# A change to a kernel

A Trainium2 kernel in Tile for eight cores. Each change is traced through the code before it is run; then its result is given, and at the end why.

## The inputs

From the reference program:

~~~python
D_MODEL = 2048
BATCH = 1
SEQ = 256
DEPTH = 2
GRID_W = 64
CTX_LEN = 256
ROT_DIM = 64
ROPE_THETA = 10000.0
EPS = 1e-6
BLOCK_Q = 128
MLA_HEADS = 6
MLA_NOPE = 128
MLA_ROPE = ROT_DIM
MLA_V = 128
MLA_Q_RANK = 512
MLA_KV_RANK = 256
NA_HEADS = 5
NA_DIM = 128
WIN_H = 8
WIN_W = 16
DIFF_HEADS = 5
DIFF_QK = ROT_DIM
DIFF_V = 2 * DIFF_QK
MLA_W = MLA_HEADS * MLA_V
NA_W = NA_HEADS * NA_DIM
DIFF_W = DIFF_HEADS * DIFF_V
MIX = MLA_W + NA_W + DIFF_W
IN_SIZES = (MLA_Q_RANK, MLA_KV_RANK, MLA_ROPE,
            NA_W, NA_W, NA_W,
            DIFF_HEADS * 2 * DIFF_QK, DIFF_HEADS * 2 * DIFF_QK, DIFF_W,
            MIX)
IN_WIDTH = int(sum(IN_SIZES))
IN_SPLITS = tuple(int(s) for s in np.cumsum(IN_SIZES)[:-1])
kernel_name = 'hybrid_mla_natten_diff_dit'
_drawn_inputs = setup_float32
def setup_float32(seed: int = 0) -> dict:
    key = jax.random.key(0)
    ks = jax.random.split(key, 20)
    def nrm(k, shape, s):
        return jax.random.normal(k, shape, jnp.float32) * s
    L, D = DEPTH, D_MODEL
    return {
        'x': nrm(ks[0], (BATCH, SEQ, D), 1.0),
        'c': nrm(ks[1], (BATCH, D), 1.0),
        'ctx': nrm(ks[2], (BATCH, CTX_LEN, D), 1.0),
        'c_ctx': nrm(ks[3], (D,), 1.0),
        'w_ada': nrm(ks[4], (L, D, 3 * D), 0.5 * D ** -0.5),
        'b_ada': nrm(ks[5], (L, 3 * D), 0.01),
        'norm_pre': 1.0 + nrm(ks[6], (L, D), 0.02),
        'norm_post': 1.0 + nrm(ks[7], (L, D), 0.02),
        'w_in': nrm(ks[8], (L, D, IN_WIDTH), D ** -0.5),
        'mla_q_norm': 1.0 + nrm(ks[9], (L, MLA_Q_RANK), 0.02),
        'mla_kv_norm': 1.0 + nrm(ks[10], (L, MLA_KV_RANK), 0.02),
        'w_uq': nrm(ks[11], (L, MLA_Q_RANK, MLA_HEADS * (MLA_NOPE + MLA_ROPE)), MLA_Q_RANK ** -0.5),
        'w_ukv': nrm(ks[12], (L, MLA_KV_RANK, MLA_HEADS * (MLA_NOPE + MLA_V)), MLA_KV_RANK ** -0.5),
        'na_rpb': nrm(ks[13], (L, NA_HEADS, 2 * WIN_H - 1, 2 * WIN_W - 1), 0.1),
        'diff_lq1': nrm(ks[14], (L, DIFF_QK), 0.1),
        'diff_lk1': nrm(ks[15], (L, DIFF_QK), 0.1),
        'diff_lq2': nrm(ks[16], (L, DIFF_QK), 0.1),
        'diff_lk2': nrm(ks[17], (L, DIFF_QK), 0.1),
        'diff_subln': 1.0 + nrm(ks[18], (L, DIFF_V), 0.02),
        'w_out': nrm(ks[19], (L, MIX, D), MIX ** -0.5),
    }
def setup_float32(seed=0):
    import zlib
    import numpy as np
    out = dict(_drawn_inputs(seed))
    spreads = {}
    factors = {'norm_pre': 4.555,
     'norm_post': 6.424,
     'mla_q_norm': 8.0,
     'mla_kv_norm': 8.0,
     'na_rpb': 8.0,
     'diff_subln': 7.524}
    for name, (base, spread) in spreads.items():
        noise = np.random.default_rng([zlib.crc32(name.encode()), seed]).standard_normal(out[name].shape)
        drawn = base * np.exp(spread * noise) if base else spread * noise
        out[name] = __import__('jax').numpy.asarray(drawn.astype(out[name].dtype))
    for name, factor in factors.items():
        out[name] = (out[name] * factor).astype(out[name].dtype)
    return out
def setup_inputs():
    return {k: jnp.asarray(v).astype(jnp.bfloat16) for k, v in setup_float32(0).items()}
~~~

## The kernel

This version passes the check below. Parts that the changes do not touch are left out, as marked.

~~~python
import math
import numpy as np
import concourse.bass as bass
from concourse import mybir
F32 = mybir.dt.float32
F32R = mybir.dt.float32r
F16 = mybir.dt.float16
BF = mybir.dt.bfloat16
AF = mybir.ActivationFunctionType
ALU = mybir.AluOpType
AX = mybir.AxisListType
GROUP = [list(range(8))]
# ... lines 13 to 46 left out
def kernel(tc, ins, outs):
# ... lines 48 to 52 left out
    pid = nc.partition_id()
    spid = apid = gpid = pid
    from contextlib import ExitStack
    with ExitStack() as es:
        P = es.enter_context(tc.sbuf_pool(name="persist", bufs=1))
# ... lines 58 to 60 left out
        psT = es.enter_context(tc.psum_pool(name="psT", bufs=1))
        psO = es.enter_context(tc.psum_pool(name="psO", bufs=1))
        psM = es.enter_context(tc.psum_pool(name="psM", bufs=1))
        def pt(shape, dt, name):
            return P.tile(shape, dt, name=name, tag=name)
        def tt(shape, dt, name, bufs=None, tag=None):
            return T.tile(shape, dt, name=name, tag=tag or name) if bufs is None else T.tile(shape, dt, name=name, tag=tag or name, bufs=bufs)
        def gather1(dst, src, pattern):
            with tc.collective(replica_groups=GROUP, shared_outs=[dst], sems=1) as cc:
                (recv,) = cc.sems
                inc = cc.remote_dma_broadcast_einops(dst, src, remote_sem=recv, repeat=pattern)
                cc.wait_inc(recv, inc, acquire=[dst])
        open_block = []
        class Block:
            def __init__(self, outs_, n):
                self.cm = tc.collective(replica_groups=GROUP, shared_outs=outs_, sems=n)
            def __enter__(self):
                self.cc = self.cm.__enter__()
                self.left = list(self.cc.sems)
                open_block.append(self)
            def __exit__(self, *a):
                open_block.pop()
                return self.cm.__exit__(*a)
        def gather(dst, src, pattern):
            if not open_block:
                gather1(dst, src, pattern)
                return
            b = open_block[-1]
            recv = b.left.pop(0)
            inc = b.cc.remote_dma_broadcast_einops(dst, src, remote_sem=recv, repeat=pattern)
            b.cc.wait_inc(recv, inc, acquire=[dst])
        ET = mybir.EngineType
        startup = tc.manual_schedule(engines={ET.PE, ET.Activation, ET.DVE, ET.Pool, ET.SP})
        startup.__enter__()
        con = pt([128, 896], BF, "con")
        identB, flipB = con[:, 0:128], con[:, 128:256]
# ... lines 97 to 99 left out
        vr2 = pt([14, 128], BF, "vr2")
        xf = [P.tile([128, 2, 2048], BF, name=f"xf{h}", tag=("wo1", "Wa1")[h]) for h in range(2)]
        xr = [tt([128, 2, 256], BF, f"xr{h}", tag=("psq1", "psq2")[h]) for h in range(2)]
        trig = pt([128, 512], F32, "trig")
        cosT, sinT = trig[:, 0:256], trig[:, 256:512]
        lv = tt([1, 4, 2, 64], BF, "lv", tag="q1")
        nc.scalar.dma_start(out=ct[:, 0, :], in_=ins["c"][0].rearrange("(p k) -> p k", p=128))
        nc.scalar.dma_start(out=ct[:, 1, :], in_=ins["c_ctx"].rearrange("(p k) -> p k", p=128))
        nc.scalar.dma_start(out=con[:, 0:384], in_=table[:, 0:384])
        nc.scalar.dma_start(out=vr[0:4, :], in_=ins["norm_pre"].rearrange("l (t p) -> (l t) p", p=128))
        nc.scalar.preload_act_table_set("natural_log_exp_and_others")
        nc.gpsimd.dma_start(out=vr[4:8, :], in_=ins["norm_post"].rearrange("l (t p) -> (l t) p", p=128))
        for t in range(2):
            nc.gpsimd.dma_start(
                out=vr[8 + t : 20 : 2, :],
                in_=ins["b_ada"].rearrange("l (a r t p) -> (l a) r t p", a=3, r=8, t=2)[:, bass.ds(pid, 1), t, :].rearrange("a o p -> (a o) p"),
            )
# ... lines 117 to 123 stand in the diff
            nc.gpsimd.dma_start(out=vr2[10:14, :], in_=ins["mla_kv_norm"].rearrange("l (t p) -> (l t) p", p=128))
            nc.gpsimd.dma_start(out=trig[:], in_=table2[:, :])
            for i, nm in enumerate(("diff_lq1", "diff_lk1", "diff_lq2", "diff_lk2")):
                nc.gpsimd.dma_start(out=lv[:, i, :, :], in_=ins[nm].rearrange("(o l) d -> o l d", o=1))
        isB = pid // 5
        headA = pid - isB * pid
        pairB = isB * pid - isB * 5
        rpd = nc.dram_tensor("rpd", [2, 465], BF, kind="Internal")
        hid = nc.s_assert_within(headA, 0, 4, skip_runtime_bounds_check_because="pid below 5, else 0")
# ... lines 133 to 136 left out
        def bias_loads():
            nc.sync.dma_start(out=con[:, 384:896], in_=table[:, 384:896])
            for l in range(2):
                for qr in range(4):
                    src = bass.AP(tensor=rpd, offset=l * 465 + (7 - qr) * 31 - 48, ap=[[1, 64], [31, 4], [1, 64]])
                    p0 = (qr % 2) * 64
                    nc.sync.dma_start(out=bg[p0 : p0 + 64, l * 2 + qr // 2, :].rearrange("p (a b) -> p a b", a=4), in_=src)
        def bias_make():
            nc.gpsimd.tensor_tensor(out=bg[:], in0=bg[:], in1=mask01.unsqueeze(1).broadcast_to([128, 4, 256]), op=ALU.mult)
# ... lines 146 to 152 stand in the diff
        uq = [None, None]
        ukv = [None, None]
        chain = []
        def wload(out, in_, depth=2):
            d = nc.sync.dma_start(out=out, in_=in_)
            if len(chain) >= depth:
                tc.add_manual_dep(d.ins, chain[-depth].ins.name, mybir.DependencyInfo(mybir.DependencyClass.Sync, mybir.DependencyReason.DATA), reason="few weight loads in flight")
            chain.append(d)
        def load_ada(l, a, tile):
            wload(
                out=tile[:, :, a * 256 : a * 256 + 256],
# ... lines 164 to 181 stand in the diff
                off = off + pairB * 256
            lo_, hi_ = min(a_, b_), max(a_ + 512, b_ + 512)
            wcopy(l, i_ * 128, nc.s_assert_within(off, lo_, min(hi_, 6592), skip_runtime_bounds_check_because="column offset of the core's own block"), 128)
        upb = (pt([128, 4, 384], BF, "uqb"), pt([128, 2, 512], BF, "ukvb"))
        def cast_up(l):
# ... lines 187 to 202 stand in the diff
                wo[1] = pt([128, 16, 256], BF, "wo1")
            wload(out=wo[l][:, 0:10:2, :], in_=w[l, 768:1408, :].rearrange("(r p) c -> p r c", p=128))
            wload(out=wo[l][:, 1:10:2, :], in_=w[l, 1408:2048, :].rearrange("(r p) c -> p r c", p=128))
            wload(out=wo[l][:, 10:16, :], in_=w[l, 0:768, :].rearrange("(r p) c -> p r c", p=128))
        load_ada(0, 1, wa[0])
        load_ada(0, 0, wa[0])
        load_x(0)
# ... lines 210 to 237 stand in the diff
        cf = pt([128, 16, 2], F32, "cf")
        nc.vector.tensor_copy(cf[:].rearrange("p k j -> p j k"), ct[:])
        def sigmoid(out, src, tmp):
            nc.scalar.activation(tmp, src, AF.Exp, scale=-1.0)
            nc.vector.tensor_scalar(out=tmp, in0=tmp, scalar1=1e18, scalar2=None, op0=ALU.min)
            nc.scalar.activation(tmp, tmp, AF.Ln, bias=1.0)
            nc.scalar.activation(out, tmp, AF.Exp, scale=-1.0)
        sgc = pt([128, 16, 2], F32, "sgc")
        ctmp = pt([128, 16, 2], F32, "ctmp")
        sigmoid(sgc[:], cf[:], ctmp[:])
        nc.vector.tensor_tensor(out=sgc[:], in0=sgc[:], in1=cf[:], op=ALU.mult)
# ... lines 249 to 254 stand in the diff
        nc.vector.tensor_copy(pv[:], pv_ps[:])
        adares = {nm: pt([128, n, 2, 2], F32, f"ada{nm}") for nm, n in (("0a", 2), ("0g", 1), ("1a", 2), ("1g", 1))}
        adaraw = {nm: pt([128, n * 2, 4], F32, f"adaraw{nm}") for nm, n in (("0a", 2), ("0g", 1), ("1a", 2), ("1g", 1))}
        gn = [pt([128, 2, 2], F32, f"gn{l}") for l in range(2)]
        m1 = pt([128, 2, 2], F32, "m1")
        def ada(l, parts, w, nm):
            n = len(parts)
            pa = psM.tile([128, n * 2, 4], F32, name="pa", tag="m")
            for i, a in enumerate(parts):
# ... lines 264 to 272 left out
            for i, a in enumerate(parts):
                for t in range(2):
                    col = 8 + l * 6 + a * 2 + t
                    nc.vector.tensor_scalar(out=res[:, i, t, :], in0=res[:, i, t, :], scalar1=pv[:, col : col + 1], scalar2=None, op0=ALU.add)
            return res
        def modcols(l, res, m):
            for t in range(2):
                nc.vector.tensor_scalar(out=m[:, t, :], in0=res[:, 0, t, :], scalar1=1.0, scalar2=pv[:, l * 2 + t : l * 2 + t + 1], op0=ALU.add, op1=ALU.mult)
        def gatecols(l, res, gi, g):
            for t in range(2):
# ... lines 283 to 320 stand in the diff
                if c % 2:
# ... lines 322 to 335 stand in the diff
            for i in range(4):
                nc.vector.tensor_scalar(out=ssd[:, i, :], in0=identB, scalar1=ssq[:, i : i + 1], scalar2=None, op0=ALU.mult)
            st0b = psM.tile([128, 512], F32, name="st0b", tag="m")
# ... lines 339 to 372 stand in the diff
        yT = [pt([128, 512], F16, f"yT{h}") for h in range(2)]
        def send_h(hf, xn, m, sh):
            ho = tt([128, 2, 256], F16, "ho", tag="dt")
            j = 1 - hf
            nc.scalar.activation(ho[:, 0, :], xn[:, 0, :], AF.Identity, scale=m[:, 0, j : j + 1], bias=sh[:, 0, j : j + 1])
            nc.vector.tensor_scalar(out=ho[:, 1, :], in0=xn[:, 1, :], scalar1=m[:, 1, j : j + 1], scalar2=sh[:, 1, j : j + 1], op0=ALU.mult, op1=ALU.add)
            gather(hT[hf][:], ho[:].rearrange("p t r -> p (t r)"), "R p f -> S p R f")
        kT = pt([128, 2, 512], F32R, "kT")
        kR = pt([128, 512], F32R, "kR")
        Vt = pt([128, 4, 256], F16, "Vt")
        qn = [pt([128, 2, 256], F32R, f"qn{h}") for h in range(2)]
        sg = [pt([128, 2, 256], F16, f"sg{h}") for h in range(2)]
        def projT(l, hf, c0):
            ps = psA.tile([128, 256], F32, name="pj", tag="pj")
            wt, d0 = wcols(l, c0)
            for k in range(16):
                m_ = 64 if c0 == KR0 else 128
                nc.tensor.matmul(ps[0:m_, :], wt[:, k, d0 : d0 + m_], hT[hf][:, k // 2, (k % 2) * 256 : (k % 2) * 256 + 256], start=k == 0, stop=k == 15)
            return ps
        lat = {}
        def lat_tile(l, hf):
            if l == 0:
                lat[l, hf] = P.tile([128, 8, 512], F16, name=f"lat0{hf}", tag=("wo1", "Wa1")[hf])
# ... lines 396 to 407 stand in the diff
            gather(dst if l else dst[:], lo[:], "R p f -> S p R f")
        def rope(src_ps, scale, outs_, src_sb=None):
            if src_sb is None:
                qs = tt([128, 256], F32R, "ropeq")
                nc.scalar.activation(qs[:], src_ps, AF.Copy, scale=scale)
            else:
                qs = src_sb
            rp = psO.tile([128, 256], F32, name="rp", tag="o")
            nc.tensor.matmul(rp[:], rotR[:], qs[:] if src_sb is None else qs, start=True, stop=True)
            t1 = tt([128, 256], F32, "ropet1")
            nc.gpsimd.tensor_tensor(out=t1[:], in0=(qs[:] if src_sb is None else qs).bitcast(F32), in1=cosT, op=ALU.mult)
# ... lines 419 to 425 left out
        def silu_g(l, hf, j, c0):
            ps = projT(l, hf, c0)
            e = tt([128, 256], F32, "sge")
            s = tt([128, 256], F32, "sgs")
            sigmoid(s[:], ps[:], e[:])
            nc.vector.tensor_tensor(out=sg[hf][:, j, :], in0=ps[:], in1=s[:], op=ALU.mult)
# ... lines 432 to 440 left out
        def transP(pn, n, PT, qt):
            tp = psT.tile([128, 4, 128], F16, name="ptp", tag="t")
# ... lines 443 to 451 left out
        def attend1(hf, j, scores, nm, pre=None):
            n = 256 if hf == 0 else 512
            PT = tt([128, 4, 256], F16, "PT", bufs=2)
            for qt in range(2):
                S = psS.tile([128, 512], F32, name="S", tag="S")
# ... lines 457 to 465 left out
        def na_attend(l, hf, pre=None):
            def scores(S, n, qt):
                q = qn[hf][:, 0, qt * 128 : qt * 128 + 128]
                nc.tensor.matmul(S[:, 0:n], q, kT[:, 0, 0:n], start=True, stop=hf == 0)
                if hf == 1:
                    nc.tensor.matmul(S[:, 256:512], flipB, brev[:, l * 2 + qt, :], start=False, stop=True)
            attend1(hf, 0, scores, "n", pre)
        def mla_attend(hf, j, pre=None):
            def scores(S, n, qt):
                nc.tensor.matmul(S[:, 0:n], qn[hf][:, j, qt * 128 : qt * 128 + 128], kT[:, j, 0:n], start=True, stop=False)
                nc.tensor.matmul(S[:, 0:n], qm[hf][:, j, qt * 128 : qt * 128 + 128], kR[:, 0:n], start=False, stop=True)
            attend1(hf, j, scores, "m", pre)
        def diff_attend(l, hf, pre=None):
            n = 256 if hf == 0 else 512
            PT = tt([128, 4, 256], F16, "PT", bufs=2)
            for qt in range(2):
                pr = []
                for j in range(2):
                    S = psS.tile([128, 512], F32, name="S", tag="S")
# ... lines 485 to 519 left out
        def mla_kv(l, hf):
            ck = latnorm(l, lat[l, hf][:, 7, :], 10 + 2 * l, 2, "k")
            for j in range(2):
                ps = psA.tile([128, 256], F32, name="pj", tag="pj")
                for k in range(2):
                    nc.tensor.matmul(ps[:], ukv[l][:, k, j * 256 : j * 256 + 128], ck[:, k, :], start=k == 0, stop=k == 1)
                nc.scalar.copy(kT[:, j, sl(hf)], ps[:])
            for rt in range(2):
                ps = psA.tile([128, 256], F32, name="pj", tag="pj")
                for k in range(2):
                    nc.tensor.matmul(ps[:], ck[:, k, rt * 128 : rt * 128 + 128], ukv[l][:, k, :].rearrange("p (j t c) -> p j t c", j=2, t=2)[:, :, 1, :], start=k == 0, stop=k == 1)
                nc.scalar.copy(Vt[:, hf * 2 + rt, :], ps[:])
        msc = 192.0 ** -0.5
        def mla_q(l, hf):
            cq = latnorm(l, lat[l, hf][:, 5:7, :].rearrange("p a b -> p (a b)"), 2 + 4 * l, 4, "q")
            for j in range(3):
                ps = psA.tile([128, 256], F32, name="pj", tag="pj")
# ... lines 537 to 540 left out
                else:
                    halves = [(qm[hf][0:64, 0, :], 0, 64), (qm[hf][64:128, 1, :], 64, 128)]
                    (rope if hf == 1 else plainq)(ps, msc, halves) if hf == 0 else rope(ps[:], msc, halves)
# ... lines 544 to 546 left out
        def armA_v(l, hf):
            for rt in range(2):
                pv_ = psA.tile([128, 256], F32, name="pj", tag="pj")
                for k in range(16):
                    o_ = (k % 2) * 256 + rt * 128
                    nc.tensor.matmul(pv_[:], hT[hf][:, k // 2, o_ : o_ + 128], Wa[l][:, k, 256:512], start=k == 0, stop=k == 15)
                nc.vector.tensor_copy(Vt[:, hf * 2 + rt, :], pv_[:])
        def armA_q(l, hf):
            nc.scalar.activation(qn[hf][:, 0, :], projT(l, hf, 512)[:], AF.Copy, scale=128.0 ** -0.5)
            halves = [(qm[hf][0:64, 0, :], 0, 64), (qm[hf][64:128, 1, :], 64, 128)]
            ps = projT(l, hf, 640)
            if hf == 1:
                rope(ps[:], 0.125, halves)
            else:
                plainq(ps, 0.125, halves)
        def armB_kv(l, hf):
            kr = tt([64, 256], F32R, "krraw", tag="r2")
            nc.scalar.copy(kr[:], projT(l, hf, KR0)[0:64, :])
            ps = psA.tile([128, 256], F32, name="pj", tag="pj")
            nc.tensor.matmul(ps[:], dupR[:], kr[:], start=True, stop=True)
            if hf == 1:
                rope(ps[:], 1.0, [(kR[:, sl(hf)], 0, 128)])
            else:
                nc.scalar.copy(kR[:, sl(hf)], ps[:])
            mla_kv(l, hf)
        def outproj(l, hf):
            yo = []
            for t in range(2):
                ps = psA.tile([128, 256], F32, name="pj", tag="pj")
                for s in range(16):
                    nc.tensor.matmul(ps[:], wo[l][:, s, t * 128 : t * 128 + 128], yA[hf][:, s // 2, (s % 2) * 256 : (s % 2) * 256 + 256], start=s == 0, stop=s == 15)
                yo.append(ps)
# ... lines 579 to 581 left out
        stgs = [None, None]
        def post_sums(l, hf):
            yo = outproj(l, hf)
            j = 1 - hf
            nq = 3 if l == 0 else 1
            w, sts = wres[hf], stsend[hf]
            sq = [tt([128, 2, 256], F32R, f"psq{i}") for i in range(nq)]
            for t in range(2):
                nc.scalar.activation(sq[0][:, t, :], yo[t][:], AF.Square)
                nc.vector.tensor_scalar(out=w[:, t, :], in0=yo[t][:], scalar1=gn[l][:, t, j : j + 1], scalar2=None, op0=ALU.mult)
            if l == 0:
                nc.scalar.activation(sq[2][:], w[:], AF.Square)
                nc.vector.tensor_tensor(out=sq[1][:], in0=w[:], in1=xT[hf][:], op=ALU.mult)
            stp = psS.tile([128, 512], F32, name="S", tag="S")
            stp2 = psS.tile([128, 512], F32, name="S", tag="S") if l == 0 else None
            for i in range(nq):
                dst = (stp if i < 2 else stp2)[:, (i % 2) * 256 : (i % 2) * 256 + 256]
                rowstat(dst, sq[i])
                nc.vector.tensor_copy(sts[:, i, :], dst[0:1, :])
        def post_gather(l, hf):
# ... lines 602 to 614 stand in the diff
            rsq(ry[:], tot[:, 0:256], 1.0 / 2048)
            r2 = None
            if l == 0:
                q1 = tt([128, 256], F32, "q1")
                nc.vector.tensor_tensor(out=q1[:], in0=tot2[:, 0:256], in1=ry[:], op=ALU.mult)
                nc.vector.scalar_tensor_tensor(out=q1[:], in0=tot[:, 256:512], scalar=2.0, in1=q1[:], op0=ALU.mult, op1=ALU.add)
                nc.vector.tensor_tensor(out=q1[:], in0=q1[:], in1=ry[:], op=ALU.mult)
                nc.vector.tensor_tensor(out=q1[:], in0=q1[:], in1=s0[:, sl(hf)], op=ALU.add)
                r2 = tt([128, 256], F32, "r2")
                rsq(r2[:], q1[:], 1.0 / 2048)
            xn = tt([128, 2, 256], F32, "xnew", tag="xn")
            nc.vector.tensor_tensor(out=xn[:], in0=w[:], in1=ry[:].unsqueeze(1).broadcast_to([128, 2, 256]), op=ALU.mult)
            nc.vector.tensor_tensor(out=xT[hf][:], in0=xn[:], in1=xT[hf][:], op=ALU.add)
            return xT[hf], r2
        def ada_gate0():
            gatecols(0, ada(0, (2,), wa[0], "0g"), 0, gn[0])
# ... lines 631 to 645 stand in the diff
        with tc.If(pid < 5) as cmp:
            armA_v(0, 0)
            armA_q(0, 0)
            armA_k(1)
            na_attend(0, 0, lambda: silu_g(0, 0, 0, 768))
            diff_attend(0, 0, lambda: silu_g(0, 0, 1, 896))
            armA_q(0, 1)
            armA_v(0, 1)
            ada_next()
        with cmp.Else():
            armB_kv(0, 0)
            mla_q(0, 0)
            mla_attend(0, 0, lambda: silu_g(0, 0, 0, 768))
            mla_attend(0, 1, lambda: silu_g(0, 0, 1, 896))
# ... lines 660 to 671 stand in the diff
            na_attend(0, 1, lambda: silu_g(0, 1, 0, 768))
            diff_attend(0, 1, lambda: silu_g(0, 1, 1, 896))
            post_sums(0, 0)
        with cmp.Else():
            mla_attend(1, 0, lambda: silu_g(0, 1, 0, 768))
            mla_attend(1, 1, lambda: silu_g(0, 1, 1, 896))
            post_sums(0, 0)
        make_s0()
        a1 = adares["1a"]
        def next_h(hf):
            xn, r2 = post_rest(0, hf)
# ... lines 683 to 701 stand in the diff
            def vg():
                armA_v(1, 1)
                silu_g(1, 1, 0, 768)
            na_attend(1, 1, vg)
            diff_attend(1, 1, lambda: silu_g(1, 1, 1, 896))
        with cmp.Else():
            armB_kv(1, 0)
            armB_kv(1, 1)
# ... lines 710 to 717 stand in the diff
        xb = tt([128, 2, 256], BF, "xb", tag="dt")
        nc.vector.tensor_copy(xb[:], xn[:])
        fp = psT.tile([128, 2, 256], BF, name="fp", tag="t")
        for t in range(2):
            for rt in range(2):
# ... lines 723 to 730 stand in the diff
                in_=fin[:, :, rt * 256 : rt * 256 + 256],
            )
        rest.__exit__(None, None, None)
~~~

## The check

Each version is built for the chip and then run in the instruction-level simulator with its race detector on. The run must end, and the outputs must be finite and agree with the reference within bounds. A version can fail by a data race, a semaphore race, a deadlock, NaN or inf, wrong values, a read of memory that it has not written, or a refusal by the build. The simulator fills memory that was never written with NaN and refuses most reads of bytes that still belong to an earlier tile. Tile gives a tile its slot at its first write; tiles of one tag take their slots in the order in which the code first writes them, while other ready work may be reordered; a deadlock over slots is found when the kernel is built.

## Change 1, to the kernel above

~~~diff
--- before.py
+++ after.py
@@ -117,7 +117,8 @@
         for hf, nm in enumerate(("ctx", "x")):
             nc.gpsimd.dma_start(out=xr[hf][:], in_=ins[nm][0][:, bass.ds(pid * 256, 256)].rearrange("(t p) d -> p t d", p=128))
         def load_x(hf):
-            wload(out=xf[hf][:], in_=ins[("ctx", "x")[hf]][0].rearrange("(t p) d -> p t d", p=128))
+            for t in range(2):
+                wload(out=xf[hf][:, t, :], in_=ins[("ctx", "x")[hf]][0, t * 128 : t * 128 + 128, :])
         def late_loads():
             nc.gpsimd.dma_start(out=vr2[0:2, :], in_=ins["diff_subln"][:, :])
             nc.gpsimd.dma_start(out=vr2[2:10, :], in_=ins["mla_q_norm"].rearrange("l (t p) -> (l t) p", p=128))
@@ -146,7 +147,7 @@
             nc.gpsimd.tensor_tensor(out=brev[:], in0=bg[:], in1=maskadd.unsqueeze(1).broadcast_to([128, 4, 256]), op=ALU.add)
         wa = [pt([128, 16, 768], BF, "wa") for _ in range(1)]
         Wa = [pt([128, 16, 512], BF, "Wa0"), None]
-        Wb = [pt([128, 16, 576], BF, "Wb0"), None]
+        Wb = [pt([128, 16, 512], BF, "Wb0"), None]
         def wcols(l, c0, n=128):
             return (Wa[l], c0) if c0 < 512 else (Wb[l], c0 - 512)
         wo = [pt([128, 16, 256], BF, "wo0"), None]
@@ -164,18 +165,15 @@
                 in_=ins["w_ada"][l, :, bass.ds(spid * 256 + a * 2048, 256)].rearrange("(p k) c -> p k c", p=128),
             )
         SLOT_A = (1472, 3392, 2112, 4032, 832, 2752, 5440, 6080)
-        SLOT_B = (0, 128, 2112, 4032, 832, 2752, 4672, 4800)
-        KR0 = 1024
+        SLOT_B = (0, 128, 768, 4032, 832, 2752, 4672, 4800)
+        KR0 = 256
         def wcopy(l, dst, off, n):
             t_, d_ = wcols(l, dst)
             wload(out=t_[:, :, d_ : d_ + n], in_=ins["w_in"][l, :, bass.ds(off, n)].rearrange("(k p) c -> p k c", p=128))
         def load_slot(l, i_):
             if l == 1 and Wb[1] is None:
-                Wb[1] = P.tile([128, 16, 576], BF, name="Wb1", tag="wa")
+                Wb[1] = P.tile([128, 16, 512], BF, name="Wb1", tag="wa")
                 Wa[1] = pt([128, 16, 512], BF, "Wa1")
-            if i_ == 8:
-                wcopy(l, KR0, 768, 64)
-                return
             a_, b_ = SLOT_A[i_], SLOT_B[i_]
             off = headA * 128 + isB * (b_ - a_) + a_
             if i_ in (0, 1, 6, 7):
@@ -187,16 +185,15 @@
             uq[l] = pt([128, 4, 384], F32R, "uq")
             ukv[l] = pt([128, 2, 512], F32R, "ukv")
             nc.gpsimd.tensor_copy(ukv[l][:], upb[1][:])
-            nc.gpsimd.tensor_copy(uq[l][:], upb[0][:])
+            heads = upb[0][:].rearrange("p k (j c) -> p k j c", j=2)
+            for (d, n, c) in ((0, 128, 0), (256, 64, 128)):
+                for j in range(2):
+                    nc.gpsimd.tensor_copy(uq[l][:, :, d + j * n : d + j * n + n], heads[:, :, j, c : c + n])
         def load_up(l):
             uqb, ukvb = upb
             gb = nc.s_assert_within(pairB, 0, 2, skip_runtime_bounds_check_because="0 below 5, then 0 to 2")
             nc.sync.dma_start(out=ukvb[:], in_=ins["w_ukv"][l, :, bass.ds(gb * 512, 512)].rearrange("(k p) c -> p k c", p=128))
-            for (dst, off, n) in ((0, 0, 128), (128, 192, 128), (256, 128, 64), (320, 320, 64)):
-                nc.sync.dma_start(
-                    out=uqb[:, :, dst : dst + n],
-                    in_=ins["w_uq"][l, :, bass.ds(gb * 384 + off, n)].rearrange("(k p) c -> p k c", p=128),
-                )
+            nc.sync.dma_start(out=uqb[:], in_=ins["w_uq"][l, :, bass.ds(gb * 384, 384)].rearrange("(k p) c -> p k c", p=128))
         def load_wout(l):
             w = ins["w_out"]
             if l == 1:
@@ -210,28 +207,25 @@
         load_slot(0, 0)
         load_slot(0, 1)
         load_x(1)
-        load_slot(0, 8)
-        load_slot(0, 2)
-        load_slot(0, 3)
+        for i_ in (2, 3):
+            load_slot(0, i_)
+        load_ada(0, 2, wa[0])
+        for i_ in (4, 5):
+            load_slot(0, i_)
         load_up(0)
-        load_ada(0, 2, wa[0])
-        for i_ in (4, 5, 6, 7):
+        for i_ in (6, 7):
             load_slot(0, i_)
         bias_loads()
-        identH = pt([128, 128], F16, "identH")
-        nc.vector.tensor_copy(identH[:], identB)
-        rotR = pt([128, 128], F32R, "rotR")
-        nc.vector.tensor_copy(rotR[:], con[:, 256:384])
-        dupR = pt([64, 128], F32R, "dupR")
-        for i in range(2):
-            nc.vector.tensor_copy(dupR[:, i * 64 : i * 64 + 64], con[0:64, 0:64])
-        onesR = pt([128, 128], F32R, "onesR")
-        nc.vector.memset(onesR[:].bitcast(F32), 1.0)
-        ones8 = pt([128, 128], F32, "ones8")
-        nc.vector.memset(ones8[:], 1.0)
+        qm = [pt([128, 2, 256], F32R, f"qm{h}") for h in range(2)]
         epsc = pt([128, 1], F32, "epsc")
         nc.vector.memset(epsc[:], EPS)
-        qm = [pt([128, 2, 256], F32R, f"qm{h}") for h in range(2)]
+        wrm = pt([128, 256], BF, "wrm")
+        nc.vector.memset(wrm[:], 1.0)
+        def keep_warm(n):
+            wps = psO.tile([128, 256], F32, name="wps", tag="o")
+            for _ in range(n):
+                nc.tensor.matmul(wps[:], wrm[:, 0:128], wrm[:], start=True, stop=True)
+        keep_warm(40)
         def rsq(out, src, scale):
             nc.scalar.activation(out, src, AF.Ln, scale=scale, bias=epsc[: out.shape[0]])
             nc.scalar.activation(out, out, AF.Exp, scale=-0.5)
@@ -249,6 +243,17 @@
         s4 = pt([128, 16, 4], F16, "s4")
         nc.vector.tensor_copy(s4[:, :, 0:2], sgc[:])
         nc.vector.tensor_tensor(out=s4[:, :, 2:4], in0=sgc[:], in1=s4[:, :, 0:2], op=ALU.subtract)
+        identH = pt([128, 128], F16, "identH")
+        nc.vector.tensor_copy(identH[:], identB)
+        rotR = pt([128, 128], F32R, "rotR")
+        nc.vector.tensor_copy(rotR[:], con[:, 256:384])
+        dupR = pt([64, 128], F32R, "dupR")
+        for i in range(2):
+            nc.vector.tensor_copy(dupR[:, i * 64 : i * 64 + 64], con[0:64, 0:64])
+        onesR = pt([128, 128], F32R, "onesR")
+        nc.vector.memset(onesR[:].bitcast(F32), 1.0)
+        ones8 = pt([128, 128], F32, "ones8")
+        nc.vector.memset(ones8[:], 1.0)
         pv_ps = psM.tile([128, 20], BF, name="pvps", tag="m")
         nc.tensor.transpose(pv_ps[:], vr[:], identB[0:20, 0:20])
         pv = pt([128, 20], F32, "pv")
@@ -283,38 +288,44 @@
                 nc.vector.tensor_scalar(out=g[:, t, :], in0=res[:, gi, t, :], scalar1=pv[:, 4 + l * 2 + t : 5 + l * 2 + t], scalar2=None, op0=ALU.mult)
         a0 = ada(0, (1, 0), wa[0], "0a")
         modcols(0, a0, a0[:, 0])
+        keep_warm(20)
         mall = pt([128, 8, 2, 2, 2], F32, "mall")
         gather(mall[:].rearrange("p r a t j -> p r (a t j)"), a0[:].rearrange("p a t j -> p (a t j)"), "R p f -> S p R f")
         ssq = pt([128, 4], F32, "ssq")
         rrow = pt([128, 4], F32, "rrow")
-        rhi = pt([128, 4], BF, "rhi")
+        hT = [pt([128, 8, 512], F16, f"hT{h}") for h in range(2)]
+        yA = list(hT)
+        ssp = pt([128, 2], F32, "ssp")
+        dgs = [tt([128, 2, 2, 128], F16, f"dg{h}", tag=("xn", "dt")[h]) for h in range(2)]
+        rhi = pt([128, 4], F16, "rhi")
         rlo = pt([128, 4], F32, "rlo")
         rh32 = pt([128, 4], F32, "rh32")
-        hT = [pt([128, 8, 512], F16, f"hT{h}") for h in range(2)]
-        yA = hT
-        def make_h(hf):
+        def h_stats(hf):
             c2 = slice(hf * 2, hf * 2 + 2)
             junk = tt([128, 2048], BF, "junk", tag="lnq")
             junk2 = tt([128, 2048], BF, "junk2", tag="lsqq")
-            dg = tt([128, 2, 2, 128], BF, "dg", tag="xn")
             nc.scalar.activation(junk[:], xf[hf][:, 0, :], AF.Square, accum_out=ssq[:, hf * 2 : hf * 2 + 1])
+            nc.scalar.activation(junk[:, 0:1024], xf[hf][:, 1, 0:1024], AF.Square, accum_out=ssp[:, 0:1])
             nc.vector.scalar_tensor_tensor(
-                out=junk2[:], in0=xf[hf][:, 1, :], scalar=1.0, in1=xf[hf][:, 1, :], op0=ALU.mult, op1=ALU.mult,
-                accum_out=ssq[:, hf * 2 + 1 : hf * 2 + 2],
+                out=junk2[:, 0:1024], in0=xf[hf][:, 1, 1024:2048], scalar=1.0, in1=xf[hf][:, 1, 1024:2048], op0=ALU.mult, op1=ALU.mult,
+                accum_out=ssp[:, 1:2],
             )
+            nc.vector.tensor_tensor(out=ssq[:, hf * 2 + 1 : hf * 2 + 2], in0=ssp[:, 0:1], in1=ssp[:, 1:2], op=ALU.add)
             rsq(rrow[:, c2], ssq[:, c2], 1.0 / 2048)
             nc.vector.tensor_copy(rhi[:, c2], rrow[:, c2])
+            for rt in range(2):
+                nc.vector.tensor_scalar(out=dgs[hf][:, rt, 0, :], in0=identB, scalar1=rrow[:, hf * 2 + rt : hf * 2 + rt + 1], scalar2=None, op0=ALU.mult)
             nc.vector.tensor_copy(rh32[:, c2], rhi[:, c2])
             nc.vector.tensor_tensor(out=rlo[:, c2], in0=rrow[:, c2], in1=rh32[:, c2], op=ALU.subtract)
             for rt in range(2):
-                for i, v in enumerate((rh32, rlo)):
-                    nc.vector.tensor_scalar(out=dg[:, rt, i, :], in0=identB, scalar1=v[:, hf * 2 + rt : hf * 2 + rt + 1], scalar2=None, op0=ALU.mult)
+                nc.vector.tensor_scalar(out=dgs[hf][:, rt, 1, :], in0=identB, scalar1=rlo[:, hf * 2 + rt : hf * 2 + rt + 1], scalar2=None, op0=ALU.mult)
+        def h_build(hf):
             j = 1 - hf
             for c in range(16):
                 ps = psA.tile([128, 256], F32, name="pj", tag="pj") if c % 5 < 3 else psS.tile([128, 256], F32, name="S", tag="S")
                 for rt in range(2):
                     for i in range(2):
-                        nc.tensor.matmul(ps[:, rt * 128 : rt * 128 + 128], xf[hf][:, rt, c * 128 : c * 128 + 128], dg[:, rt, i, :], start=i == 0, stop=i == 1)
+                        nc.tensor.matmul(ps[:, rt * 128 : rt * 128 + 128], xf[hf][:, rt, c * 128 : c * 128 + 128], dgs[hf][:, rt, i, :], start=i == 0, stop=i == 1)
                 t = c % 2
                 dst = hT[hf][:, c // 2, t * 256 : t * 256 + 256]
                 sc, sh = mall[:, c // 2, 0, t, j : j + 1], mall[:, c // 2, 1, t, j : j + 1]
@@ -322,14 +333,11 @@
                     nc.vector.tensor_scalar(out=dst, in0=ps[:], scalar1=sc, scalar2=sh, op0=ALU.mult, op1=ALU.add)
                 else:
                     nc.scalar.activation(dst, ps[:], AF.Identity, scale=sc, bias=sh)
-        make_h(0)
+        h_stats(0)
+        h_build(0)
         late_loads()
         for h in range(2):
             nc.gpsimd.memset(qm[h][:].bitcast(F32), 0.0)
-        pv_ps2 = psM.tile([128, 14], BF, name="pvps2", tag="m")
-        nc.tensor.transpose(pv_ps2[:], vr2[:], identB[0:14, 0:14])
-        pv2 = pt([128, 14], F32, "pv2")
-        nc.vector.tensor_copy(pv2[:], pv_ps2[:])
         s0 = pt([128, 512], F32, "s0")
         def make_s0():
             ssd = tt([128, 4, 128], F32, "ssd", tag="w")
@@ -339,34 +347,40 @@
             for i in range(4):
                 nc.tensor.matmul(st0b[:, i * 128 : i * 128 + 128], ones8[:], ssd[:, i, :], start=True, stop=True)
             nc.vector.tensor_copy(s0[:], st0b[:])
-        lp = tt([1, 2, 2, 64], F32, "lp", tag="ry")
-        nc.vector.tensor_tensor(out=lp[:, 0], in0=lv[:, 0], in1=lv[:, 1], op=ALU.mult)
-        nc.vector.tensor_tensor(out=lp[:, 1], in0=lv[:, 2], in1=lv[:, 3], op=ALU.mult)
-        ls = pt([1, 4], F32, "ls")
-        nc.vector.reduce_sum(ls[:], lp[:].rearrange("o a l d -> o (a l) d"), axis=AX.X)
-        le = pt([1, 4], F32, "le")
-        nc.scalar.activation(le[:], ls[:], AF.Exp)
+        pv2 = pt([128, 14], F32, "pv2")
+        lamc = pt([128, 2], F32, "lamc")
+        sublnc = pt([128, 2], F32, "sublnc")
+        xT = []
         lm = pt([1, 2], F32, "lm")
         li = [0.8 - 0.6 * math.exp(-0.3 * i) for i in range(2)]
-        nc.vector.tensor_tensor(out=lm[:], in0=le[:, 0:2], in1=le[:, 2:4], op=ALU.subtract)
-        for l in range(2):
-            nc.vector.tensor_scalar(out=lm[:, l : l + 1], in0=lm[:, l : l + 1], scalar1=float(li[l]), scalar2=None, op0=ALU.add)
-        lam_ps = psM.tile([128, 2], F32, name="lamps", tag="m")
-        nc.tensor.matmul(lam_ps[:], ones8[0:1, :], lm[:], start=True, stop=True)
-        lamc = pt([128, 2], F32, "lamc")
-        nc.vector.tensor_copy(lamc[:], lam_ps[:])
-        sublnc = pt([128, 2], F32, "sublnc")
-        for l in range(2):
-            nc.vector.tensor_scalar(out=sublnc[:, l : l + 1], in0=pv2[:, l : l + 1], scalar1=float(1.0 - li[l]), scalar2=None, op0=ALU.mult)
-        xT = []
-        for hf in range(2):
-            tp = psT.tile([128, 2, 256], BF, name="xtp", tag="t")
-            for t in range(2):
-                for rt in range(2):
-                    nc.tensor.transpose(tp[:, t, rt * 128 : rt * 128 + 128], xr[hf][:, rt, t * 128 : t * 128 + 128], identB)
-            x_ = pt([128, 2, 256], F32, f"xT{hf}")
-            nc.vector.tensor_copy(x_[:], tp[:])
-            xT.append(x_)
+        def small_work():
+            pv_ps2 = psM.tile([128, 14], BF, name="pvps2", tag="m")
+            nc.tensor.transpose(pv_ps2[:], vr2[:], identB[0:14, 0:14])
+            nc.vector.tensor_copy(pv2[:], pv_ps2[:])
+            lp = tt([1, 2, 2, 64], F32, "lp", tag="ry")
+            nc.vector.tensor_tensor(out=lp[:, 0], in0=lv[:, 0], in1=lv[:, 1], op=ALU.mult)
+            nc.vector.tensor_tensor(out=lp[:, 1], in0=lv[:, 2], in1=lv[:, 3], op=ALU.mult)
+            ls = pt([1, 4], F32, "ls")
+            nc.vector.reduce_sum(ls[:], lp[:].rearrange("o a l d -> o (a l) d"), axis=AX.X)
+            le = pt([1, 4], F32, "le")
+            nc.scalar.activation(le[:], ls[:], AF.Exp)
+            nc.vector.tensor_tensor(out=lm[:], in0=le[:, 0:2], in1=le[:, 2:4], op=ALU.subtract)
+            for l in range(2):
+                nc.vector.tensor_scalar(out=lm[:, l : l + 1], in0=lm[:, l : l + 1], scalar1=float(li[l]), scalar2=None, op0=ALU.add)
+        def small_work2():
+            lam_ps = psM.tile([128, 2], F32, name="lamps", tag="m")
+            nc.tensor.matmul(lam_ps[:], ones8[0:1, :], lm[:], start=True, stop=True)
+            nc.vector.tensor_copy(lamc[:], lam_ps[:])
+            for l in range(2):
+                nc.vector.tensor_scalar(out=sublnc[:, l : l + 1], in0=pv2[:, l : l + 1], scalar1=float(1.0 - li[l]), scalar2=None, op0=ALU.mult)
+            for hf in range(2):
+                tp = psT.tile([128, 2, 256], BF, name="xtp", tag="t")
+                for t in range(2):
+                    for rt in range(2):
+                        nc.tensor.transpose(tp[:, t, rt * 128 : rt * 128 + 128], xr[hf][:, rt, t * 128 : t * 128 + 128], identB)
+                x_ = pt([128, 2, 256], F32, f"xT{hf}")
+                nc.vector.tensor_copy(x_[:], tp[:])
+                xT.append(x_)
         def rowstat(dst_ps, sq, n=2):
             for t in range(n):
                 nc.tensor.matmul(dst_ps, onesR[:], sq[:, t, :], start=t == 0, stop=t == n - 1)
@@ -396,12 +410,14 @@
             elif hf == 0:
                 both = P.tile([128, 2, 8, 512], F16, name="lat1", tag="Wa0")
                 lat[1, 0], lat[1, 1] = both[:, 0], both[:, 1]
-        def shared_slots(l, hf):
+        def shared_slots(l, hf, mid=None):
             lo = tt([128, 512], F16, "lo", bufs=2, tag="pn")
             for i in range(2):
                 ps = projT(l, hf, i * 128)
                 nc.scalar.copy(kT[:, i, sl(hf)], ps[:])
                 nc.vector.tensor_copy(lo[:, i * 256 : i * 256 + 256], ps[:])
+                if mid and i == 0:
+                    mid()
             if l == 0:
                 lat_tile(l, hf)
             dst = lat[l, hf]
@@ -602,13 +618,14 @@
             nq = 3 if l == 0 else 1
             sts = stsend[hf]
             stg = stgs[hf]
-            gather(stg[:, 0:nq, :].rearrange("p a b -> p (a b)"), sts[:, 0:nq, :].rearrange("p a b -> p (a b)"), "R p f -> S (R p) f")
+            dst = stg[:, 0:nq, :].rearrange("p a b -> p (a b)") if l == 0 else stl[:]
+            gather(dst, sts[:, 0:nq, :].rearrange("p a b -> p (a b)"), "R p f -> S (R p) f")
         def post_rest(l, hf):
             nq = 3 if l == 0 else 1
             w, stg = wres[hf], stgs[hf]
             tot = psS.tile([128, 512], F32, name="S", tag="S")
             tot2 = psS.tile([128, 512], F32, name="S", tag="S") if l == 0 else None
-            nc.tensor.matmul(tot[:, 0 : min(nq, 2) * 256], ones8[0:8, :], stg[:, 0 : min(nq, 2), :].rearrange("p a b -> p (a b)"), start=True, stop=True)
+            nc.tensor.matmul(tot[:, 0 : min(nq, 2) * 256], ones8[0:8, :], (stg[:, 0:2, :].rearrange("p a b -> p (a b)") if l == 0 else stl[:]), start=True, stop=True)
             if l == 0:
                 nc.tensor.matmul(tot2[:, 0:256], ones8[0:8, :], stg[:, 2, :], start=True, stop=True)
             ry = tt([128, 256], F32, "ry")
@@ -631,15 +648,17 @@
         def ada_next():
             modcols(1, ada(1, (1, 0), wa[0], "1a"), m1)
             gatecols(1, ada(1, (2,), wa[0], "1g"), 0, gn[1])
+        shared_slots(0, 0, lambda: h_stats(1))
+        keep_warm(10)
+        h_build(1)
+        shared_slots(0, 1, small_work)
+        small_work2()
+        ada_gate0()
+        cast_up(0)
+        bias_make()
         startup.__exit__(None, None, None)
         rest = tc.manual_schedule(engines={ET.SP, ET.Pool})
         rest.__enter__()
-        shared_slots(0, 0)
-        make_h(1)
-        shared_slots(0, 1)
-        ada_gate0()
-        cast_up(0)
-        bias_make()
         for a_ in (1, 0, 2):
             load_ada(1, a_, wa[0])
         load_up(1)
@@ -660,12 +679,16 @@
             armB_kv(0, 1)
             mla_q(0, 1)
             ada_next()
-        for i_ in (0, 1, 2, 3):
-            load_slot(1, i_)
         load_wout(0)
-        for i_ in (4, 5, 6, 7, 8):
+        for i_ in range(8):
             load_slot(1, i_)
         load_wout(1)
+        stgs[0] = tt([8, 3, 256], F32, "stgs0", tag="stg0")
+        stgs[1] = tt([8, 3, 256], F32, "stgs1", tag="lsqq")
+        stl = pt([8, 256], F32, "stl")
+        lat_tile(1, 0)
+        big = Block([hT[0][:], stgs[0][:], hT[1][:], stgs[1][:], lat[1, 0], lat[1, 1], stl[:]], 12)
+        big.__enter__()
         gather(yA[0][:], yT[0][:], "R p f -> S p R f")
         cast_up(1)
         with tc.If(pid < 5) as cmp:
@@ -683,19 +706,20 @@
             hn = tt([128, 2, 256], F32, "xn")
             nc.vector.tensor_tensor(out=hn[:], in0=xn[:], in1=r2[:].unsqueeze(1).broadcast_to([128, 2, 256]), op=ALU.mult)
             send_h(hf, hn, m1, a1[:, 1])
-        lat_tile(1, 0)
-        stgs[0] = tt([8, 3, 256], F32, "stgs0", tag="stg0")
-        stgs[1] = tt([8, 3, 256], F32, "stgs1", tag="lsqq")
-        with Block([stgs[0][:], yA[1][:], hT[0][:], stgs[1][:], lat[1, 0]], 7):
-            post_gather(0, 0)
-            gather(yA[1][:], yT[1][:], "R p f -> S p R f")
-            next_h(0)
-            post_sums(0, 1)
-            post_gather(0, 1)
-            shared_slots(1, 0)
-            armA_v(1, 0)
-            next_h(1)
-            shared_slots(1, 1)
+        rest.__exit__(None, None, None)
+        exch = tc.manual_schedule(engines={ET.PE, ET.Activation, ET.DVE, ET.Pool, ET.SP})
+        exch.__enter__()
+        post_gather(0, 0)
+        gather(yA[1][:], yT[1][:], "R p f -> S p R f")
+        next_h(0)
+        post_sums(0, 1)
+        post_gather(0, 1)
+        shared_slots(1, 0, lambda: next_h(1))
+        armA_v(1, 0)
+        shared_slots(1, 1)
+        exch.__exit__(None, None, None)
+        rest = tc.manual_schedule(engines={ET.SP, ET.Pool})
+        rest.__enter__()
         with tc.If(pid < 5) as cmp:
             armA_k(1)
             armA_q(1, 1)
@@ -710,8 +734,8 @@
             mla_q(1, 1)
             mla_attend(1, 0, lambda: silu_g(1, 1, 0, 768))
             mla_attend(1, 1, lambda: silu_g(1, 1, 1, 896))
-        gather(yA[1][:], yT[1][:], "R p f -> S p R f")
-        stgs[1] = tt([8, 3, 256], F32, "stgs2", tag="stg0")
+        gather(yA[0][:], yT[1][:], "R p f -> S p R f")
+        yA[0], yA[1] = hT[1], hT[0]
         post_sums(1, 1)
         post_gather(1, 1)
         xn, _ = post_rest(1, 1)
@@ -723,8 +747,9 @@
                 nc.tensor.transpose(fp[:, rt, t * 128 : t * 128 + 128], xb[:, t, rt * 128 : rt * 128 + 128], identB)
         fo = tt([128, 512], BF, "fo", tag="dsq")
         nc.vector.tensor_copy(fo[:], fp[:].rearrange("p a b -> p (a b)"))
-        fin = pt([128, 8, 512], BF, "hT0")
-        gather(fin[:], fo[:], "R p f -> S p R f")
+        fin = hT[1][:].bitcast(BF)
+        gather(fin, fo[:], "R p f -> S p R f")
+        big.__exit__(None, None, None)
         for rt in range(2):
             nc.sync.dma_start(
                 out=outs[0][0, rt * 128 : rt * 128 + 128, :].rearrange("p (r d) -> p r d", r=8),
~~~

### Trace

**Step 1. Hunks in diff order.**
- `load_x`: two row-block loads into `xf[hf][:, t, :]`.
- `Wb0`/`Wb1` shrink to 512 columns. `SLOT_B[2]` becomes 768, `KR0` becomes 256, slot 8 is gone.
- `cast_up`/`load_up`: one DMA for `uqb`, with the head reorder moved to Pool copies.
- Load order changes. `wrm` and `keep_warm` (psO, tag "o") are added; constants are written later.
- `make_h` splits into `h_stats`/`h_build`, with F16 `dgs` on tags xn and dt, and new `ssp`. `yA = list(hT)`.
- `small_work`, `small_work2`: moved code. `shared_slots` gains `mid`.
- `post_gather`/`post_rest` use `stl` at layer 1.
- `startup` now covers the layer-0 shared slots.
- One `Block` named `big`, 12 semaphores, spans from the first `yA[0]` gather to `fin`. It replaces the 7-semaphore block and the separate gathers.
- A manual schedule `exch` is added. The last y gather goes to `hT[0]`, and `fin` is a bitcast of `hT[1]`.

**Step 2. Column slots.** Does every core still find its weights? For arm B, `headA` = 0, so slot 2 has `off` = 768 (bounds 768 to 2624). 128 columns land in Wa 256:384, and `projT(l, hf, KR0)` reads Wa 256:320, which is the 64 rope columns. For arm A, slot 2 is still 2112 + headA·128, read by `armA_v` as `Wa[l][:, k, 256:512]`, not through `projT`. Slots 4 to 7 fill Wb 0:512. No printed reader reaches column 1024.

**Step 3. `uq`.** `heads` splits 384 as j=2, c=192. Copies: j=0 puts c 0:128 in 0:128; j=1 puts it in 128:256; rope c 128:192 goes to 256:320 and 320:384. The removed DMAs (0,0,128), (128,192,128), (256,128,64), (320,320,64) give the same layout. Pool reads and writes SBUF only. Equal.

**Step 4. `h_stats`.** Is the row sum whole? ACT covers row block 0 and the first 1024 of block 1; DVE covers 1024:2048; `ssp[:, 0:1]` plus `ssp[:, 1:2]` goes to `ssq`. `dgs[..,0,:]` is `rrow` rounded to F16, `rhi` is the same rounding, and `rlo` is the rest, so high plus low restores `rrow`. BF stationary with F16 moving operand already occurs in `projT` (Wa with hT). In PSUM, rt=0 finishes its pair before rt=1's `start` clears the bank's bits; the Trainium skill's page on PSUM says the clear takes bits and not data, so the finished half stays.

**Step 5. Slots in startup.** `lat00` takes tag wo1 from `xf0`: `h_build(0)` precedes `shared_slots(0, 0)`. `lat01` takes Wa1 from `xf1`: `h_build(1)` precedes `shared_slots(0, 1)`. `dgs[1]` on dt is read last in `h_build(1)`, before `ho`. `wrm` is memset before `keep_warm`. `small_work` and `small_work2` fill `pv2`, `lamc`, `sublnc`, `xT` before the first If. `wps` is never read, so it holds nothing beyond its matmuls. No cycle appears.

**Step 6. Space and counts.** Wb0 falls by 16·64·2 = 2048 bytes; `wrm` adds 512 and `stl` 1024, with small extras. No growth worth a sum. Semaphores taken inside `big`: yA0, post_gather(0,0), yA1, h0, post_gather(0,1), h1, lat10, lat11, yT1, post_gather(1,1), fin: 11 of 12. `pop(0)` never runs dry; one stays unused.

**Step 7. Repeated writes into one shared buffer.** Formerly `gather(yA[0]...)`, the last y gather and `fin` were each their own collective, and the block began after the second If. Now the outs are handed over once at `big.__enter__()`. Every later remote write into a buffer that a peer reads after that needs an order, which here has to come from the data exchange itself. This assumes that a collective obtains peers' readiness once, as its single `shared_outs` list suggests; the helper's body is not printed.

`hT[0]`, second write (h0): core k sends after `post_rest(0, 0)`, which consumes core c's sums, which c sent after `outproj(0, 0)` read `yA[0]`. Ordered.

`hT[1]`, yA1: core c reads `hT[1]` in `silu_g(0, 1, ...)` after `big.__enter__()`. Core k queues yA1 after `post_gather(0, 0)`, whose wait needs c's sums. The order holds if that wait sits on the issuing queue; `exch` and `rest` keep Pool and SP in written order. On c, the sums come from `outproj`, whose "pj" tiles follow those of `silu_g`. It holds under that reading.

`hT[1]`, h1: needs c's sums of `post_sums(0, 1)`, after c read `yA[1]`. Ordered.

**Step 8. `hT[0]`, third write.** The changed line is `gather(yA[0][:], yT[1][:], ...)`, where `yA[0]` is `hT[0]`, written by every core k into every core c. Which reads of layer-1 `hT[0]` does c make? `shared_slots(1, 0)` and `armA_v(1, 0)` are in `exch`. In the Else arm, cores 5, 6, 7 run `armB_kv(1, 0)`, whose second line calls `projT(l, hf, KR0)[0:64, :]` with hf = 0: sixteen matmuls with `hT[0][:, k // 2, ...]` as moving operand, k=0 at row 0 and k=15 at row 7.

Does k's send wait for anything c does after those matmuls? The last message c sends before them is the lat11 gather in `shared_slots(1, 1)`. The If follows `exch`, so the matmuls come after that projection on c's PE. c's next message is its own yT[1], after the whole arm.

Take k = 0 and c = 6. Core 0 runs `armA_k(1)`, `armA_q(1, 1)`, `vg`, two attentions, then broadcasts. Its inputs are local `hT[1]` and its own kT and Vt; it has already received everything up to lat11. Nothing it waits for comes from core 6's If body. A core 6 stalled at the top of its arm would have `hT[0]` rows overwritten under its PE reads.

**Step 9. Could another edge close it?** A dependency on k's own reads of its local `hT[0]` orders k's send only against k. `wait_inc(..., acquire=[dst])` acts after arrival, on the reader's side. The earlier form wrote `hT[1]` through a collective of its own after the If, so readiness was gathered anew; that wait has gone with it. No printed line replaces it. The swap steers clear of the `hT[1]` reads in the last If but meets this one on arm B.

**Step 10. `fin` into `hT[1]`.** Core k sends after `post_rest(1, 1)`, which needs c's sums, which follow c's `outproj(1, 1)` on the same PE after the layer-1 reads of `hT[1]`. `yA[1]` is then `hT[0]`, the buffer just gathered. `stl` is written once remotely, then read. These close. `stgs[1]` on tag lsqq is last read in `post_rest(0, 1)`; whether the collective's exit touches it is not printed.

**Step 11. Weighing.** Columns, precision, slots and space hold. The fault found is the broadcast of yT[1] into `hT[0]` against `armB_kv(1, 0)` on cores 5 to 7. In usual timing the read comes early in the arm, so values may come out right, but no semaphore orders the two accesses. The forecast is that the race detector reports them. Less likely are a pass, should the collective renew readiness per transfer, and a deadlock over slots held to `big`'s exit.

Verdict before the run: it fails with a data race (chance of passing: 27 in 100).

### Result

The version failed with a data race.

~~~text
concourse.bass_interp.WorkerRaceCondition: Worker process crashed during simulation: 1 (exit code 1), 2 (exit code 1), 3 (exit code 1), 4 (exit code 1), 5 (exit code 1), 6 (exit code 1), 7 (exit code 1), 8 (exit code 1)
Worker 1 raised bass_rust.RaceCondition: Multi-core race on hT1_368: prior op issued by core 0, current op issued by core 3 (detected on core 0)
WRITE(hT1_368) without proper synchronization with prior op READ(hT1_368) which is core 0 PE instruction #1344, but this WRITE is only synchronized with core 0 PE instructions through #1090.
Prior Instruction I-1822 :  PE Matmult out=[dt.float32@pj_1815_set:[[256, 128], [1, 256]]] in=[dt.float16@hT1_368_set+1536:[[4096, 128], [1, 256]], dt.bfloat16@Wb0_150_set+3456:[[8192, 128], [1, 128]]] start_tensor_calc=False stop_tensor_calc=False tile_size=(128, 128) tile_position=(0, 0) ldweights=False  layer=timed_kernel
Current Instruction I-2112 :  PL RemoteDMABroadcastHostgenTriggerAnt wait:S[DMAHOSTGEN1_88]>=32 out=[dt.float16@hT1_368_set:[[4096, 128], [1, 4096]]] in=[dt.float16@yT1_502_set:[[512, 128], [1, 512]]] contiguous_bytes=1024 remote_sem=106 remote_sem_name=collective_5_88 local_sem_update=SyncUpdate(sync_type='semaphore', id=133, ant_name='DMAHOSTGEN1_88', update_mode='sem-add-imm', update_value=16, update_reg=None) src_stride_d=0 src_stride_i=262144 src_stride_j=0 dst_stride_s=1024 dst_stride_i=262144 dst_stride_j=0 dim_i=128 dim_j=1 dst_shared=False cce=0 cce_dtype=0 replica_group_size=8 port_p [cut]
Prior Instruction Traceback:
File "kernel.py", line 696, in kernel
diff_attend(0, 1, lambda: silu_g(0, 1, 1, 896))
File "kernel.py", line 512, in diff_attend
pre()
File "kernel.py", line 696, in <lambda>
diff_attend(0, 1, lambda: silu_g(0, 1, 1, 896))
File "kernel.py", line 443, in silu_g
ps = projT(l, hf, c0)
File "kernel.py", line 404, in projT
~~~

## Trying a fix

Core 3 broadcasts `yT[1]` into `hT1`, while core 0's PE instruction #1344 reads it; core 3 is ordered only after #1090. The read's offsets 1536 and 3456 give k=6 of `silu_g(0, 1, 1, 896)`. `big` takes readiness before that If. Step 7 relied on the wait in `post_gather(0, 0)`, but `wait_inc` only declares a count and does not hold this Pool send; `yT[1]` does not depend on `stgs[0]`. The message is cut after `port_p`. Readiness must follow the If, so `yA[0]` gets its own collective and the block opens afterwards. The last `yT[1]` send has the same slip against `armB_kv(1, 0)`: its `hT[0]` reads follow every message received. A second block after the layer-1 If supplies that order and keeps the buffer swap.

~~~diff
--- before.py
+++ after.py
@@ -688,6 +688,4 @@
         stl = pt([8, 256], F32, "stl")
         lat_tile(1, 0)
-        big = Block([hT[0][:], stgs[0][:], hT[1][:], stgs[1][:], lat[1, 0], lat[1, 1], stl[:]], 12)
-        big.__enter__()
         gather(yA[0][:], yT[0][:], "R p f -> S p R f")
         cast_up(1)
@@ -710,12 +708,13 @@
         exch = tc.manual_schedule(engines={ET.PE, ET.Activation, ET.DVE, ET.Pool, ET.SP})
         exch.__enter__()
-        post_gather(0, 0)
-        gather(yA[1][:], yT[1][:], "R p f -> S p R f")
-        next_h(0)
-        post_sums(0, 1)
-        post_gather(0, 1)
-        shared_slots(1, 0, lambda: next_h(1))
-        armA_v(1, 0)
-        shared_slots(1, 1)
+        with Block([hT[0][:], stgs[0][:], hT[1][:], stgs[1][:], lat[1, 0], lat[1, 1]], 7):
+            post_gather(0, 0)
+            gather(yA[1][:], yT[1][:], "R p f -> S p R f")
+            next_h(0)
+            post_sums(0, 1)
+            post_gather(0, 1)
+            shared_slots(1, 0, lambda: next_h(1))
+            armA_v(1, 0)
+            shared_slots(1, 1)
         exch.__exit__(None, None, None)
         rest = tc.manual_schedule(engines={ET.SP, ET.Pool})
@@ -735,20 +734,20 @@
             mla_attend(1, 0, lambda: silu_g(1, 1, 0, 768))
             mla_attend(1, 1, lambda: silu_g(1, 1, 1, 896))
-        gather(yA[0][:], yT[1][:], "R p f -> S p R f")
-        yA[0], yA[1] = hT[1], hT[0]
-        post_sums(1, 1)
-        post_gather(1, 1)
-        xn, _ = post_rest(1, 1)
-        xb = tt([128, 2, 256], BF, "xb", tag="dt")
-        nc.vector.tensor_copy(xb[:], xn[:])
-        fp = psT.tile([128, 2, 256], BF, name="fp", tag="t")
-        for t in range(2):
-            for rt in range(2):
-                nc.tensor.transpose(fp[:, rt, t * 128 : t * 128 + 128], xb[:, t, rt * 128 : rt * 128 + 128], identB)
-        fo = tt([128, 512], BF, "fo", tag="dsq")
-        nc.vector.tensor_copy(fo[:], fp[:].rearrange("p a b -> p (a b)"))
-        fin = hT[1][:].bitcast(BF)
-        gather(fin, fo[:], "R p f -> S p R f")
-        big.__exit__(None, None, None)
+        with Block([hT[0][:], stl[:], hT[1][:]], 3):
+            gather(yA[0][:], yT[1][:], "R p f -> S p R f")
+            yA[0], yA[1] = hT[1], hT[0]
+            post_sums(1, 1)
+            post_gather(1, 1)
+            xn, _ = post_rest(1, 1)
+            xb = tt([128, 2, 256], BF, "xb", tag="dt")
+            nc.vector.tensor_copy(xb[:], xn[:])
+            fp = psT.tile([128, 2, 256], BF, name="fp", tag="t")
+            for t in range(2):
+                for rt in range(2):
+                    nc.tensor.transpose(fp[:, rt, t * 128 : t * 128 + 128], xb[:, t, rt * 128 : rt * 128 + 128], identB)
+            fo = tt([128, 512], BF, "fo", tag="dsq")
+            nc.vector.tensor_copy(fo[:], fp[:].rearrange("p a b -> p (a b)"))
+            fin = hT[1][:].bitcast(BF)
+            gather(fin, fo[:], "R p f -> S p R f")
         for rt in range(2):
             nc.sync.dma_start(
~~~

Both blocks now take readiness after the Ifs whose reads the remote writes would overtake. The first carries seven gathers: two of sums, yA1, two of h and two of lat. The second carries three: yT[1], the last sums and `fin`. Repeated writes to `hT[1]` in the first block follow the peers' sums. No tile is added. Remaining risks are the first block's entry and exit inside `exch`, and a fault that the first race hid; a pass is likelier than not. Chance of passing: 77 in 100.

The patched version passed the check.

The pass confirms that the reported race is gone; the patched version was not run on a chip. The first block is a cure: its readiness now follows the reads of `hT[1]`. The second block answers step 8's unreported pair and was not tested alone, so its need is not proven. The patch gives up the single handshake: `yA[0]` gets its readiness from its own collective, and the final three gathers share that of the second block. No further place to mend shows.

## Why change 1 failed

What `cc.wait_inc` does decides the case: it executes nothing by default and holds this core's later accesses of the buffers in `acquire`, but not the later `yT[1]` send, which touches none of them. Before the change, the `Block` opened after the layer-0 `If`, and its readiness protected the reads of `hT[1]` there. The change opened `big` before that `If`, and nothing else orders a peer's `yT[1]` send after those reads.

The message shows no wrong byte; core 3 sends only after its own arm, which does not order core 0's reads.

The trace in hindsight. The verdict, a data race, was right, but on another pair: step 8 blamed `hT[0]` against `armB_kv(1, 0)`, and the run reports `hT[1]` against `silu_g(0, 1, 1, 896)`.

Step 7 met the real pair and closed it falsely: "The order holds if that wait sits on the issuing queue". The wait sits on no queue, and the close rested on a guess about the helper.

Step 8's "it has already received everything up to lat11" lacks support for the same reason; no printed line of arm A reads `lat`.

Step 8's own fault was never reported by a run. The patched version takes readiness again after that arm, so its pass does not show whether the pair would have raced. Step 6's count of 11 gathers stands: one for `yA[0]`, seven in the first block and three in the second.

To carry over. When a collective block is opened earlier, list every read of its shared outputs between the old and the new entry, and for each remote write find what orders the send after those reads: an instruction that the send waits for and that reads data which the peer sent after them, a wait with `block_collective=True` on such data, or a readiness taken after them, as in the patch. By default a `cc.wait_inc` orders later accesses of its acquired buffers, not a later send in the same block that touches none of them.
